# A change to a kernel

A Trainium2 kernel in raw Bass. Each change is traced through the code before it is run; then its result is given, and at the end why.

## The inputs

From the reference program:

~~~python
D_MODEL = 1024
BATCH = 1
SEQ = 512
DEPTH = 2
HEAD_DIM = 64
N_HEADS = 16
DIL_WINDOWS = (128, 512, 2048)
DIL_RATES = (1, 4, 16)
N_DIL = 3
N_KV_HEADS = 2
CMP_STRIDE = 16
CMP_LEN = 32
CMP_HIDDEN = 128
SEL_BLOCK = 64
N_SELECT = 16
SLIDE_WINDOW = 512
D_FF = 2816
Q_BLOCK = 128
ROPE_THETA = 10000.0
EPS = 1e-6
DEPTH_2 = 1
D_MIX = D_MODEL
D_LRU = D_MIX // 2
D_CONV = D_MIX - D_LRU
LRU_HEADS = 8
LRU_HEAD_DIM = D_LRU // LRU_HEADS
LRU_CONV_WIDTH = 4
LRU_C = 8.0
LRU_A_MIN = 0.9
LRU_A_MAX = 0.999
CONV_GROUPS = 8
CONV_GROUP_DIM = D_CONV // CONV_GROUPS
CONF_KERNEL = 31
PEER_HEADS = 8
PEER_N_KEYS = 128
PEER_N_EXPERTS = PEER_N_KEYS ** 2
PEER_D_QUERY = 256
PEER_HALF = PEER_D_QUERY // 2
PEER_TOPK = 16
PEER_BLOCK = 128
_drawn_inputs = setup_inputs
def setup_inputs(seed=0):
    out = dict(first_inputs(seed))
    for name, value in second_inputs(seed + 1).items():
        if name != "x":
            out[name + "_2"] = value
    return out
def setup_inputs(seed=0):
    import zlib
    import numpy as np
    out = dict(_drawn_inputs(seed))
    spreads = {}
    factors = {'a_q_gain': 6.881,
     'a_k_gain': 7.149,
     'kv_norm_g': 4.644,
     'kv_k_gain': 8.0,
     'b_q_gain': 8.0,
     'lru_b_rg_2': 36.591,
     'lru_b_ig_2': 7.661,
     'conf_norm_g_2': 13.964,
     'conf_norm_b_2': 15.289,
     'beta_lru_2': 17.473,
     'beta_conv_2': 18.682,
     'ffn_norm_g_2': 15.642,
     'final_norm_g_2': 8.694,
     'mix_norm_g_2': 2.744}
    for name, (base, spread) in spreads.items():
        noise = np.random.default_rng([zlib.crc32(name.encode()), seed]).standard_normal(out[name].shape)
        drawn = base * np.exp(spread * noise) if base else spread * noise
        out[name] = __import__('jax').numpy.asarray(drawn.astype(out[name].dtype))
    for name, factor in factors.items():
        out[name] = (out[name] * factor).astype(out[name].dtype)
    return out
~~~

## The kernel

This version passes the check below. Parts that the changes do not touch are left out, as marked.

~~~python
import concourse.bass as bass
import numpy as np
from concourse import mybir
from contextlib import ExitStack
F32 = mybir.dt.float32
F32R = mybir.dt.float32r
BF16 = mybir.dt.bfloat16
U32 = mybir.dt.uint32
ALU = mybir.AluOpType
ACT = mybir.ActivationFunctionType
AX = mybir.AxisListType
P = 128
T = 512
D = 1024
# ... lines 15 to 17 left out
HD = 64
NH = 16
# ... lines 20 to 22 left out
NB = T // P
# ... lines 24 to 39 left out
def scratch(k, ctx, name, shape, dt=F32):
    k.made += 1
    return ctx.enter_context(k.nc.sbuf_tensor(f"{name}_{k.made}", shape, dt))
# ... lines 43 to 46 left out
def two_step(eng, count, body, start=0):
# ... lines 48 to 63 left out
def split_hi(k, i, c):
    if isinstance(i, int) and i * 2 + c >= N_SLABS:
        return
    k.nc.scalar.wait_ge(k.raw_in[c % 2], 16 * (i + c // 2 + 1))
    k.nc.scalar.wait_ge(k.slab_used, 2 * i + c + 1)
    k.nc.scalar.activation(k.whi[:, c % 2, :], k.raw[:, c % 2, :], ACT.Copy).then_inc(k.hi_in, 1)
def split_lo(k, i, c):
    if isinstance(i, int) and i * 2 + c >= N_SLABS:
        return
    nc = k.nc
    nc.vector.wait_ge(k.hi_in, 2 * i + c + 1)
    nc.vector.tensor_tensor(k.wlo[:, c % 2, :], k.raw[:, c % 2, :], k.whi[:, c % 2, :].bitcast(F32),
                            ALU.subtract).then_inc(k.raw_free, 1)
# ... lines 77 to 93 left out
class Ada:
# ... lines 95 to 116 left out
        k, ve = self.k, self.k.nc.vector
# ... lines 118 to 122 left out
        k, ve = self.k, self.k.nc.vector
        ve.wait_ge(self.s["used"], 16 * i + 8 * half + 8 + self.ring)
        at = bass.ds(16 * i + 8 * (half + self.base), KT)
# ... lines 126 to 128 left out
    def gains(self, groups):
        k, ve = self.k, self.k.nc.vector
        ve.wait_ge(self.s["read"], groups)
        for g in range(self.base, self.base + groups):
# ... lines 133 to 138 left out
            sub, kind = divmod(g - 11 * l, 3)
# ... lines 140 to 218 left out
        last = k.nc.tensor.matmul(bank(k, SUM_BANK, 1, b), total[:, b * P:(b + 1) * P], k.ones[:, 0:1],
                                  start=b == 0, stop=b == NB - 1)
# ... lines 221 to 224 left out
        last = k.nc.tensor.matmul(bank(k, SUM_BANK, 1, b), ring[:, n % 2, b * P:(b + 1) * P], k.ones[:, 0:1],
                                  start=n == 0 and b == 0, stop=n == KT - 1 and b == NB - 1)
# ... lines 227 to 233 left out
    V = k.nc.vector
# ... lines 235 to 241 left out
        last = k.nc.tensor.matmul(bank(k, rb, P, b * P), k.r4[:, 1, b:b + 1].to_broadcast([P, P]), k.ident[:],
                                  start=True, stop=True)
# ... lines 244 to 251 left out
def norm_low(k, ve, stage, gain, shift, rb, permuted=False, between=None):
    V = k.nc.vector
# ... lines 254 to 274 left out
def stage_ffn(k, name, norm, gate, d=None, ada_base=None):
# ... lines 276 to 411 left out
def bank(k, b, n=T, at=0):
    return k.ps[:, b * T + at:b * T + at + n]
def heads(ap, n=8):
    return ap.rearrange("p (h d) -> p h d", h=n)
def over_heads(ap, n=8):
    return ap.unsqueeze(1).to_broadcast([P, n, ap.shape[1]])
# ... lines 418 to 421 left out
def stage_project_dilated(k, d, hf, norm, qkT, vt, mask):
    nc = k.nc
    f = FIRST["qkv"] + 18 * hf
    with ExitStack() as ctx:
        def sb(name, shape, dt=F32):
            return scratch(k, ctx, name, shape, dt)
        sq, t, a, b = (sb("dp_" + n, [P, T]) for n in ("sq", "t", "a", "b"))
        rot = sb("dp_rot", [P, NB, T])
        ss = sb("dp_ss", [P, 8])
        rinv = sb("dp_rinv", [P, 8])
        rope, gains = sb("dp_rope", [P, NB, 2, HD]), sb("dp_gains", [P, 6, HD])
        tab = sb("dp_tab", [P, NB, 2, HD])
# ... lines 434 to 460 left out
            pe.sem_inc(s["tr"], 4)
# ... lines 462 to 497 left out
            act.sem_inc(s["trc"], 4)
# ... lines 499 to 516 left out
        def _(ve):
            V = nc.vector
            ve.sem_inc(s["freed"], 4)
# ... lines 520 to 522 left out
            with ve.Fori(0, 3) as g:
                for c in range(3):
# ... lines 525 to 539 left out
                    for r in range(NB):
# ... lines 541 to 544 left out
                        V.tensor_scalar(ss[:], ss[:], 1.0 / HD, EPS, ALU.mult, ALU.add).then_inc(s["var"], 1)
# ... lines 546 to 554 left out
                        ve.wait_ge(s["tr"], n + 1)
                        V.tensor_tensor(rot[:, r, :], a[:], b[:], ALU.add).then_inc(s["rot"], 1)
                        ve.wait_ge(s["rot"], n + 1)
    k.heads += hf == 0
def stage_attend_dilated(k, d, hf, qkT, vt, mask):
    nc = k.nc
    U = 4 * NB
    with ExitStack() as ctx:
        def sb(name, shape, dt=F32):
# ... lines 564 to 570 left out
        kept = k.h[:].rearrange("p k t -> p (k t)").bitcast(F32R).rearrange("p (a k t) -> p a k t", a=2, k=4)
        s = signals(k, ctx, "da_", ("s0", "s", "max", "maxed", "neg", "exp", "w", "scaled", "tr", "copied", "pv", "pv0", "high", "o", "back"))
        blk = ctx.enter_context(nc.Block(no_gpsimd_drain=True))
        def rows(h2):
# ... lines 575 to 587 left out
        def _(pe):
            def scores(u):
# ... lines 590 to 592 left out
                for g in range(3):
                    for h2 in range(2):
                        q = qkT[rows(h2), 0, g, p, rq * P:(rq + 1) * P]
                        if g == 0:
                            to = bank(k, 2 * h2)
                            keys = qkT[rows(h2), 1, g, p, :].rearrange("p (r i m) -> p i r m", r=NB, i=NB)
                        else:
                            to = bank(k, 2 * h2 + 1, P, (g - 1) * P)
                            keys = qkT[rows(h2), 1, g, p, rq * P:(rq + 1) * P]
# ... lines 602 to 604 left out
            def turn(u, h2, half):
# ... lines 606 to 613 left out
                last.then_inc(s["tr"], 1)
# ... lines 615 to 654 left out
        def _(act):
# ... lines 656 to 660 left out
            def copies(u, h2):
                p, rq = divmod(u, NB)
                v = 2 * u + h2
                act.wait_ge(s["tr"], 2 * v + 1)
                if rq == 0 and p:
                    act.wait_ge(s["pv0"], 2 * p - 1 + h2)
                A(pt0[:, h2, 0:3, rq, :], k.ps[:, 4 * T:4 * T + 480].rearrange("p (i m) -> p i m", i=3)[:, :, 0:HD], ACT.Copy)\
                    .then_inc(s["copied"], 1)
                act.wait_ge(s["tr"], 2 * v + 2)
                A(pt0[:, h2, 3, rq, :], bank(k, 5, HD, HD), ACT.Copy).then_inc(s["copied"], 1)
                if u > 1:
                    act.wait_ge(s["pv"], v - 3)
                A(pt1[:, u % 2, h2, :], bank(k, 5, 2 * P, P), ACT.Copy).then_inc(s["copied"], 1)
            def high(p):
                act.wait_ge(s["pv0"], 2 * p + 2)
                A(out_hi(p), bank(k, 6 + p % 2), ACT.Copy).then_inc(s["high"], 1)
# ... lines 677 to 687 left out
        def _(ve):
            V = nc.vector
            def maxima(u, h2):
# ... lines 691 to 693 left out
                if u > 2:
                    ve.wait_ge(s["tr"], 2 * (v - 6) + 2)
                band = mask[:, 0:7, :].rearrange("p a m -> p (a m)").rearrange("p (i n) -> p i n", i=NB)[:, :, 96 - 32 * rq:224 - 32 * rq]
                blocks = lambda ap: ap.rearrange("p (i n) -> p i n", i=NB)
# ... lines 698 to 734 left out
def stage_out_projection(k, name, gate, permuted=False, attention=True, saved=False, lru=None):
    nc = k.nc
    f = FIRST[name]
    with ExitStack() as ctx:
# ... lines 739 to 745 left out
        def _(sp):
            if attention:
                sp.wait_ge(s["tr"], KT)
            if attention or saved:
                sp.dma_start(k.h[:].rearrange("p k t -> p (k t)"), k.h_dram).then_inc(s["h_back"], 16)
# ... lines 751 to 753 left out
        def _(pe):
            for kt in range(KT if attention else 0):
                for r in range(NB):
                    last = nc.tensor.transpose(bank(k, kt, P, r * P), o[:, r, kt * P:(kt + 1) * P], k.ident[:])
                last.then_inc(s["tr"], 1)
            if lru is not None:
                slab_ready(k, 0, f)
                for kt in (4, 5, 6, 7, 0, 1, 2, 3):
                    if kt < 4:
                        pe.wait_ge(s["lo"], kt + 1)
                    for half in range(2):
                        last = mm3(k, out(half), f % 2, kt * 256 + half * P, k.xh[:, kt, :], k.xl[:, kt, :],
                                   kt == 4, kt == 3)
                        if kt == 3:
                            last.then_inc(k.slab_used if half else s["y"], 1)
            for c in range(0 if lru is None else 1, 4):
                slab_ready(k, 0, f + c)
                for half in range(2):
# ... lines 772 to 777 left out
                    last.then_inc(k.slab_used if half else s["y"], 1)
            norm_total(k, pe, total)
        @blk.scalar
        def _(act):
            for kt in range(KT if attention else 0):
                act.wait_ge(s["tr"], kt + 1)
                nc.scalar.activation(k.xh[:, kt, :], bank(k, kt), ACT.Copy).then_inc(s["hi"], 1)
            for kt in range(0 if lru is None else 4):
                act.wait_ge(s["scaled"], kt + 1)
                nc.scalar.activation(k.xh[:, kt, :], lru[:, kt, :], ACT.Copy).then_inc(s["hi"], 1)
# ... lines 788 to 796 left out
        def _(ve):
# ... lines 798 to 812 left out
            for c in range(4):
                split_lo(k, 0, f + 1 + c)
                for half in range(2):
                    m = 2 * c + half
                    ve.wait_ge(*((k.slab_used, f + c + 3) if half else (s["y"], c + 1)))
# ... lines 818 to 845 left out
    stage_out_projection(k, "awo", gate, permuted=True, attention=False, saved=True)
def stage_shared_kv(k, d, mod):
    nc = k.nc
    f = FIRST["wkv"]
    NC = 31
    with ExitStack() as ctx:
        def sb(name, shape, dt=F32):
            return scratch(k, ctx, name, shape, dt)
        w1, w2 = sb("phi1", [P, 2, 16, P]), sb("phi2", [P, 2, HD])
        pos = sb("cmp_pos", [P, 2, 32])
        ct = sb("cmp_t", [P, 2, T])
        win = sb("cmp_win", [P, 2, 16, 2, NC])
        hid = sb("cmp_hid", [P, 4, NC])
        rope, gains = sb("kv_rope", [P, NB, 2, HD]), sb("kv_gains", [P, 3, HD])
        sq, t, a, b, rot = (sb("kv_" + n, [P, NB, 2, HD]) for n in ("sq", "t", "a", "b", "rot"))
        st = sb("kv_st", [P, 2, 8])
# ... lines 862 to 868 stand in the diff
        k2 = k.ps[0:NC, 7 * T:7 * T + 2 * HD].rearrange("p (h d) -> p h d", h=2)
        @blk.sync
        def _(sp):
            for dst, src in ((w1[:], d["phi_w1"]), (w2[:], d["phi_w2"]), (pos[:], d["cmp_pos"]),
                             (rope[:], d["rope_nat"]), (gains[:], d["gains"][:, 7:10, :])):
# ... lines 874 to 887 stand in the diff
            norm_spread(k, pe, SUM_BANK)
            slab_ready(k, 0, f)
            for kt in range(KT):
                norm_tile(k, pe, kt)
                for i in range(2):
                    last = mm3(k, bank(k, 4 + i), f % 2, kt * 256 + i * P, k.xh[:, kt, :], k.xl[:, kt, :],
                               kt == 0, kt == KT - 1)
            last.then_inc(k.slab_used, 1)
            for c in (1, 2):
                slab_ready(k, 0, f + c)
                if c == 2:
                    pe.wait_ge(s["freed"], 1)
                for r in range(NB):
                    for kt in range(KT):
# ... lines 902 to 907 stand in the diff
                    pe.wait_ge(s["win"], 1)
                    for i in range(2):
                        for l in range(16):
                            last = nc.tensor.matmul(bank(k, 6, 2 * NC, i * 64), w1[:, i, l, :],
# ... lines 912 to 936 stand in the diff
            act.wait_ge(k.slab_used, f + 3)
# ... lines 938 to 967 stand in the diff
            norm_low(k, ve, ct, mod[0], mod[1], SUM_BANK, between=lambda: split_lo(k, 0, f + 1))
            ve.wait_ge(s["const"], 80)
            ve.wait_ge(s["ct"], 1)
            blocks = ct[:].rearrange("p i (c l) -> p i l c", l=16)
            for i in range(2):
                for part in range(2):
                    for odd in range(2):
                        for h in range(2):
                            src = slice(HD * h, HD * h + HD)
                            last = V.tensor_tensor(win[HD * odd:HD * odd + HD, i, 8 * part:8 * part + 8, h, :],
                                                   blocks[src, i, odd::2, part:part + NC],
                                                   pos[src, i, 16 * part + odd:16 * part + 16:2].unsqueeze(2)
                                                   .to_broadcast([HD, 8, NC]), ALU.add)
            last.then_inc(s["win"], 1)
            split_lo(k, 0, f + 2)
            def norm(c, rows, squares, source, dest, stat, gain):
                ve.wait_ge(s["sq"], c)
                V.tensor_reduce(stat[0], squares, AX.X, ALU.add).then_inc(s["red"], 1)
                ve.wait_ge(s["red"], c)
                V.tensor_scalar(stat[0], stat[0], 1.0 / HD, EPS, ALU.mult, ALU.add).then_inc(s["var"], 1)
                ve.wait_ge(s["std"], c)
                V.reciprocal(stat[1], stat[0]).then_inc(s["rinv"], 1)
                ve.wait_ge(s["rinv"], c)
                V.tensor_tensor(dest, source, stat[1].unsqueeze(len(dest.shape) - 1).to_broadcast(list(dest.shape))
                                if len(dest.shape) == 3 else
                                stat[1].rearrange("p (r h) -> p r h", h=2).unsqueeze(3).to_broadcast(list(dest.shape)),
                                ALU.mult).then_inc(s["tn"], 1)
                ve.wait_ge(s["tn"], c)
# ... lines 996 to 1021 stand in the diff
    f = FIRST["wq"]
    with ExitStack() as ctx:
        def sb(name, shape, dt=F32):
            return scratch(k, ctx, name, shape, dt)
        sq, a, b = (sb("nq_" + n, [P, T]) for n in ("sq", "a", "b"))
        q = sb("nq_q", [P, NB, 2, T])
        gT = sb("nq_gT", [48, T])
        rope, tab = sb("nq_rope", [P, NB, 2, HD]), sb("nq_tab", [P, NB, 2, HD])
        wg, wgh, wgl = sb("nq_wg", [P, KT, 48]), sb("nq_wgh", [P, KT, 48], F32R), sb("nq_wgl", [P, KT, 48], F32R)
        gains = sb("nq_gains", [P, 1, HD])
# ... lines 1032 to 1038 stand in the diff
        @blk.sync
        def _(sp):
            for dst, src in ((rope[:], d["rope_nat"]), (gains[:], d["gains"][:, 6:7, :]), (wg[:], d["w_gate"])):
                sp.dma_start(dst, src).then_inc(s["const"], 16)
            load_slab(k, sp, 0, f + 2)
            sp.dma_start(kT[:], k.kv_dram["kT"]).then_inc(s["keys"], 16)
            sp.wait_ge(s["zero"], 4)
            sp.dma_start(kcp[:, :, 0:31], k.kv_dram["kcT"]).then_inc(s["keys"], 16)
            blocks = vz[:, HD:HD + 16 * P].rearrange("p (n a d) -> p n a d", a=2, d=HD)
            sp.dma_start(blocks[:, :, 0, :], k.kv_dram["vn"].rearrange("p i b (v d) -> p (i b v) d", d=HD)).then_inc(s["kept"], 16)
            for h in range(2):
# ... lines 1050 to 1060 stand in the diff
            nc.gpsimd.memset(vcb[:], 0.0).then_inc(s["zero"], 1)
            nc.gpsimd.memset(vz[:, 0:16 * P].rearrange("p (n a d) -> p n a d", a=2, d=HD)[:, :, 0, :], 0.0).then_inc(s["zero"], 1)
            nc.gpsimd.memset(vz[:, 16 * P:16 * P + HD], 0.0).then_inc(s["zero"], 1)
        @blk.tensor
        def _(pe):
            def transposes(c):
                for r in range(NB):
                    pe.wait_ge(s["q"], 4 * c + r + 1)
                    for i in range(2):
                        n = 8 * c + 2 * r + i
                        if n >= 4:
                            pe.wait_ge(s["trc"], n - 3)
                        for pair in range(4):
                            last = nc.tensor.transpose(bank(k, 4 + n % 4, P, pair * P),
                                                       q[:, r, i, pair * P:(pair + 1) * P], k.ident[:])
                        last.then_inc(s["tr"], 1)
            norm_spread(k, pe, SUM_BANK)
            for c in range(2):
                for part in range(2):
                    slab_ready(k, 0, f + 2 * c + part)
                    for r in range(NB):
                        if part == 0 and c == 1:
                            pe.wait_ge(s["freed"], r + 1)
# ... lines 1084 to 1092 left out
                    last.then_inc(k.slab_used, 1)
                    if part == 1 and c == 0:
                        pe.wait_ge(s["wgl"], 1)
                        out = k.ps[0:48, 4 * T:5 * T]
                        for kt in range(KT):
                            nc.tensor.matmul(out, wgh[:, kt, :], k.xh[:, kt, :], start=kt == 0, stop=False)
                            nc.tensor.matmul(out, wgh[:, kt, :], k.xl[:, kt, :], start=False, stop=False)
                            last = nc.tensor.matmul(out, wgl[:, kt, :], k.xh[:, kt, :], start=False, stop=kt == KT - 1)
                        last.then_inc(s["gates"], 1)
                    if part == 0 and c == 1:
                        pe.wait_ge(s["gT"], 1)
                        for r in range(NB):
                            last = nc.tensor.transpose(bank(k, 5, 48, 64 * r), gT[:, r * P:(r + 1) * P], k.ident[0:48, 0:48])
                        last.then_inc(s["gtr"], 1)
                        pe.wait_ge(s["gcopy"], 1)
                        transposes(0)
# ... lines 1109 to 1116 stand in the diff
                                         ACT.Copy).then_inc(s["trc"], 1)
            norm_high(k, act, q[:, 0], norm[1], lambda: split_hi(k, 0, f + 1))
            act.wait_ge(s["const"], 48)
            nc.scalar.activation(wgh[:], wg[:], ACT.Copy).then_inc(s["wgh"], 1)
            for c in range(2):
                if c == 1:
                    act.wait_ge(s["gates"], 1)
                    nc.scalar.activation(gT[:], k.ps[0:48, 4 * T:5 * T], ACT.Sigmoid).then_inc(s["gT"], 1)
                    split_hi(k, 0, f + 2 * c + 1)
                    act.wait_ge(s["gtr"], 1)
                    nc.scalar.activation(gates[:, :, 0:48], bank(k, 5, 4 * 64).rearrange("p (r n) -> p r n", r=NB)[:, :, 0:48],
                                         ACT.Copy).then_inc(s["gcopy"], 1)
                    copies(0)
                split_hi(k, 0, f + 2 * c + 2)
                if c == 0:
                    act.wait_ge(s["keys"], 32)
                    nc.scalar.activation(kc[0:HD, 0, :], kcp[:].rearrange("p v n -> p (v n)"), ACT.Copy)
                    nc.scalar.activation(kk[0:HD, 0, :], kT[:].rearrange("p b v t -> p (b v t)"), ACT.Copy).then_inc(s["keys_hi"], 1)
# ... lines 1135 to 1146 stand in the diff
            norm_low(k, ve, q[:, 0], norm[0], norm[1], SUM_BANK, between=lambda: split_lo(k, 0, f + 1))
            ve.wait_ge(s["wgh"], 1)
            V.tensor_tensor(wgl[:], wg[:], wgh[:].bitcast(F32), ALU.subtract).then_inc(s["wgl"], 1)
            V.tensor_tensor(tab[:, :, 0, :], rope[:, :, 0, :], gains[:].to_broadcast([P, NB, HD]), ALU.mult)
            V.tensor_tensor(tab[:, :, 1, 0:32], rope[:, :, 1, 0:32], gains[:, :, 32:64].to_broadcast([P, NB, 32]), ALU.mult)
            V.tensor_tensor(tab[:, :, 1, 32:64], rope[:, :, 1, 32:64], gains[:, :, 0:32].to_broadcast([P, NB, 32]), ALU.mult)\
                .then_inc(s["tab"], 1)
            for c in range(2):
                if c == 1:
                    split_lo(k, 0, f + 2 * c + 1)
                split_lo(k, 0, f + 2 * c + 2)
                if c == 0:
                    ve.wait_ge(s["keys_hi"], 1)
                    V.tensor_tensor(kc[0:HD, 1, :], kcp[:].rearrange("p v n -> p (v n)"), kc[0:HD, 0, :].bitcast(F32), ALU.subtract)
                    V.tensor_tensor(kk[0:HD, 1, :], kT[:].rearrange("p b v t -> p (b v t)"), kk[0:HD, 0, :].bitcast(F32),
                                    ALU.subtract).then_inc(s["keys_lo"], 1)
                    ve.wait_ge(s["tab"], 1)
                for r in range(NB):
# ... lines 1165 to 1171 stand in the diff
                        ve.wait_ge(s["tr"], 2 * r + 2)
                    V.tensor_tensor(heads(q[:, r, 0, :]), raw, over_heads(gains[:, 0, :]), ALU.mult)
                    rope_mul(V, raw, heads(a[:]), heads(b[:]), tab[:, r, 0, :], tab[:, r, 1, :]).then_inc(s["mul"], 1)
# ... lines 1175 to 1180 stand in the diff
            V.reciprocal(ss[:], rs[:]).then_inc(s["var"], 1)
            ve.wait_ge(s["var"], 2)
            V.tensor_scalar(rs[:], ss[:], HD ** -0.5, None, ALU.mult)
    k.heads += 1
def stage_attend_nsa(k, d, qT, gates, rs, kk, kc, vz, vcb):
    nc = k.nc
    NC, G, PAIRS = 32, 2 * NH, NH // 2
    with ExitStack() as ctx:
        def sb(name, shape, dt=F32):
            return scratch(k, ctx, name, shape, dt)
        qs = sb("na_q", [P, 4, 2, T], F32R)
        sm = sb("na_sm", [P, 4, 10 * P])
        smc = sb("na_smc", [P, 2, NB, 2, NC])
        ptc = sb("na_ptc", [2 * NC, 2, T])
        causal, mcmp = sb("na_causal", [P, T]), sb("na_cmp", [P, NB, NC])
        mx, ng, den = sb("na_mx", [P, 4, NB]), sb("na_ng", [P, 4, NB]), sb("na_den", [P, 4, NB])
# ... lines 1197 to 1236 left out
        def _(pe):
# ... lines 1238 to 1265 left out
            def turn(g, c):
# ... lines 1267 to 1274 left out
                last.then_inc(s["tr"], 1)
            def turn_c(p):
# ... lines 1277 to 1281 left out
                last.then_inc(s["tr"], 1)
# ... lines 1283 to 1300 left out
            for g in range(-4, G + 1):
                ahead, now, turned = g + 4 < G, 0 <= g < G, 0 <= g + 1 < G
# ... lines 1303 to 1330 left out
        def _(act):
            A = nc.scalar.activation
            own, _, src = queries(0)
            A(qs[own, 0, :, :], src, ACT.Copy).then_inc(s["qhi0"], 1)
# ... lines 1335 to 1344 left out
            def scale_last(g):
                at, n = span(3)
                act.wait_ge(s["w"], g + 1)
                A(sm[:, g % 4, at:at + n], sm[:, g % 4, at:at + n], ACT.Copy, scale=w[:, g % 2, 3:4]).then_inc(s["scaled3"], 1)
            def copy(g, c):
                n = chunk(g, c)
                act.wait_ge(s["tr"], n + 1)
                if g > 2:
                    act.wait_ge(s[("pv0", "pv1", "pv2")[c]], (g - 3) // 2 + 1)
                A(pt_at(g, c, 0, WIDTH[c]), bank(k, 2 + n % 4, WIDTH[c]), ACT.Copy).then_inc(s["copied"], 1)
            def copy_c(p):
                n = chunk_c(p)
                act.wait_ge(s["tr"], n + 1)
                if p > 1:
                    act.wait_ge(s["pvc"], p - 1)
                A(ptc[:, p % 2, :], k.ps[0:2 * NC, (2 + n % 4) * T:(3 + n % 4) * T], ACT.Copy).then_inc(s["copied"], 1)
            def out_high(p):
                act.wait_ge(s["pvc"], p + 1)
                act.wait_ge(s["pv2"], 2 * p + 2)
                A(k.xh[:, p, :], bank(k, 6 + p % 2), ACT.Copy).then_inc(s["xh"], 1)
# ... lines 1365 to 1383 left out
        def _(ve):
            V = nc.vector
            def maximum(g, b):
# ... lines 1387 to 1389 left out
                if b == 0 and g > 3:
                    ve.wait_ge(s["tr"], chunk(g - 4, 2) + 1)
# ... lines 1392 to 1398 left out
            def weights(g):
# ... lines 1400 to 1405 left out
                V.tensor_tensor(w[:, g % 2, :], rd[:, g % 2, :], gates[:, :, NH * (1 + i) + h], ALU.mult).then_inc(s["w"], 1)
# ... lines 1407 to 1418 left out
            def shifted_c(p):
# ... lines 1420 to 1423 left out
                if p > 1:
                    ve.wait_ge(s["tr"], chunk_c(p - 2) + 1)
                V.tensor_tensor(c, bank(k, u % 2, 2 * NB * NC).rearrange("p (b h n) -> p b h n", b=NB, h=2),
                                mcmp[:].unsqueeze(2).to_broadcast([P, NB, 2, NC]), ALU.add).then_inc(s["maxed"], 1)
                ve.wait_ge(s["maxed"], u + 1)
                flat = mc[:].rearrange("p b h -> p (b h)")
                V.tensor_reduce(flat, groups, AX.X, ALU.max).then_inc(s["cmax"], 1)
# ... lines 1431 to 1438 left out
            def scaled_c(p):
# ... lines 1440 to 1444 left out
                V.tensor_reduce(flat, groups, AX.X, ALU.add).then_inc(s["csum"], 1)
# ... lines 1446 to 1450 left out
                V.tensor_tensor(wc[:], rc[:], gates[:, :, 2 * p:2 * p + 2], ALU.mult).then_inc(s["cw"], 1)
                ve.wait_ge(s["cw"], p + 1)
                V.tensor_tensor(groups, groups, wc[:].rearrange("p b h -> p (b h)").unsqueeze(2)
                                .to_broadcast([P, 2 * NB, NC]), ALU.mult).then_inc(s["cscaled"], 1)
# ... lines 1455 to 1490 left out
def stage_nsa(k, d, norm, gate):
    nc = k.nc
    with ExitStack() as ctx:
        qT = scratch(k, ctx, "nsa_qT", [P, 2, 8, T])
        kk = scratch(k, ctx, "nsa_k", [P, 2, 2 * 2 * T], F32R)
        kc = scratch(k, ctx, "nsa_kc", [P, 2, 2 * 32], F32R)
        vz = scratch(k, ctx, "nsa_v", [P, 17 * P])
        vcb = scratch(k, ctx, "nsa_vc", [64, 2, P])
        gates = scratch(k, ctx, "nsa_gates", [P, NB, 64])
# ... lines 1500 to 1512 left out
    V = k.nc.vector
# ... lines 1514 to 1522 left out
    V = k.nc.vector
# ... lines 1524 to 1542 left out
    V = k.nc.vector
# ... lines 1544 to 1546 left out
    for n, (tap, to, at, size) in enumerate(((0, 2, 0, T - 2), (1, 1, 0, T - 1), (3, 0, 1, T - 1))):
# ... lines 1548 to 1628 left out
def stage_mixer(k, d, norm):
    nc = k.nc
    with ExitStack() as ctx:
        z = scratch(k, ctx, "mx_z", [P, 16, T])
        y = scratch(k, ctx, "mx_y", [P, 8, T])
        with ExitStack() as both:
# ... lines 1635 to 1639 left out
            rows = scratch(k, both, "cv_rows", [8, 4, P])
# ... lines 1641 to 1649 left out
def stage_branches(k, z, y, glu, acc, diag, xc, wgt, gones, rows, sel, ls, mx):
    nc = k.nc
    with ExitStack() as ctx:
# ... lines 1653 to 1660 left out
        turned = xc[0:8, 0, :]
# ... lines 1662 to 1890 left out
TD = NBD * P
ROWS = 4
# ... lines 1893 to 1904 left out
def stage_peer(k, d, norm, out):
# ... lines 1906 to 1908 left out
    PAIRS = 4 * 16 + 12 * 4
    with ExitStack() as ctx:
        def into(stack):
            return lambda name, shape, dt=F32: scratch(k, stack, name, shape, dt)
# ... lines 1913 to 1917 left out
        rows, x_tok = sb("ph_rows", [P, ROWS, D]), sb("ph_x", [P, D])
# ... lines 1919 to 1923 left out
        with ExitStack() as part:
            sb = into(part)
            keys = sb("pr_keys", [P, 16, P])
# ... lines 1927 to 1935 left out
        with ExitStack() as part:
            sb = into(part)
            g = sb("ps_g", [P, 2, P, 32])
            st = sb("ps_t", [P, 3, TD])
            a, b = sb("ps_a", [P, 4, 4, P]), sb("ps_b", [P, 4, 4, P])
            minus_i, minus_g, dist = sb("ps_mi", [P, TD]), sb("ps_mg", [P, TD]), sb("ps_dist", [P, P])
        with ExitStack() as part:
# ... lines 1943 to 1947 left out
            sq, ot, gain = sb("px_sq", [P, D]), sb("px_o", [P, 2, D]), sb("px_gain", [P, D])
# ... lines 1949 to 2054 left out
        def query(pe, i, c, n):
            slab_ready(k, i, n)
            first = isinstance(i, int)
# ... lines 2058 to 2092 left out
        def values(pe, h, j, first=False, final=False):
# ... lines 2094 to 2096 left out
            for r in ((2, 0, 1) if first else range(NBD)):
                if first and r < 2:
                    pe.wait_ge(s["ug"], 2 * (N_U - 2 + r) + 2 + 4)
                tok = slice(r * P, (r + 1) * P)
# ... lines 2101 to 2509 left out
def constants(np):
# ... lines 2511 to 2514 left out
    rope = np.stack([np.concatenate([c, c], 1), np.concatenate([-s, s], 1)], 1)
# ... lines 2516 to 2540 left out
def more_layouts(np, a):
    f = np.float32
    gains = np.concatenate([a["a_q_gain"][0], a["a_k_gain"][0], a["b_q_gain"], a["kv_k_gain"]], 0).astype(f)
    out = constants(np)
    out.update(
        gains=np.broadcast_to(gains[None], (P, 10, HD)),
        keys=np.asarray(a["peer_sub_keys_2"], f).reshape(16, P, P).transpose(2, 0, 1),
# ... lines 2548 to 2558 left out
def build(nc, d, out):
# ... lines 2560 to 2562 left out
    with ExitStack() as ctx:
        def sb(name, shape, dt=F32):
            return ctx.enter_context(nc.sbuf_tensor(name, shape, dt))
# ... lines 2566 to 2569 left out
        k.ident = sb("ident", [P, P])
# ... lines 2571 to 2579 left out
        k.ps = ctx.enter_context(nc.psum_tensor("ps", [P, 8 * T], F32))
# ... lines 2581 to 2587 left out
        k.slab_used = ctx.enter_context(nc.semaphore("slab_used"))
# ... lines 2589 to 2592 left out
        k.h_dram = nc.dram_tensor("h_dram", [P, KT * T], F32).ap()
        k.kv_dram = {n: nc.dram_tensor(f"{n}_dram", shape, F32).ap() for n, shape in (
# ... lines 2595 to 2616 left out
def layouts(np, x, c, norm_g, w_ada, b_ada, ffn_w_in, ffn_w_out, a_w_qkv, a_q_gain, a_k_gain, a_w_o, kv_norm_g,
# ... lines 2618 to 2631 left out
    def put(name, a, at=0):
# ... lines 2633 to 2660 left out
    a = dict(
        x=np.asarray(x, f)[0].T.reshape(KT, P, T).transpose(1, 0, 2),
        cols=np.concatenate([cols[n] for n in COLS], 1),
        ident=np.eye(P, dtype=f), c_rows=np.broadcast_to(np.asarray(c, f), (P, D)), w_ada=np.concatenate(ada, 0), slabs=slabs,
# ... lines 2665 to 2678 left out
~~~

## The check

Each version is built for the chip and then run in the instruction-level simulator with its race detector on. The run must end, and the outputs must be finite and agree with the reference within bounds. A version can fail by a data race, a semaphore race, a deadlock, NaN or inf, wrong values, a read of memory that it has not written, or a refusal by the build. The simulator fills memory that was never written with NaN and refuses most reads of bytes that still belong to an earlier tile.

## Change 1, to the kernel above

~~~diff
--- before.py
+++ after.py
@@ -862,7 +862,7 @@
         kT, vn = sb("nsa_kT", [HD, 2, 2, T]), sb("nsa_v", [P, 2, NB, P])
         kcT, vc = sb("nsa_kcT", [HD, 2, 31]), sb("nsa_vc", [31, 2, HD])
         s = signals(k, ctx, "kv_", ("const", "ct", "hid", "sq", "std", "kt", "win", "red", "var", "rinv", "tn", "gn", "mul", "rot",
-              "freed", "ph1", "tr", "ph2", "trc", "kc", "vc", "kept"))
+              "freed", "half", "ph1", "tr", "ph2", "trc", "kc", "vc", "kept"))
         blk = ctx.enter_context(nc.Block(no_gpsimd_drain=True))
         def tok(c0, n):
             return k.ps[:].rearrange("p (b n) -> p b n", b=8)[:, 0:NB, c0:c0 + n]
@@ -874,14 +874,14 @@
                 sp.dma_start(dst, src).then_inc(s["const"], 16)
             for c in range(3):
                 load_slab(k, sp, 0, f + 2 + c)
+            sp.wait_ge(s["vc"], 1)
+            sp.dma_start(k.kv_dram["vc"], vc[:]).then_inc(s["kept"], 16)
+            sp.wait_ge(s["kc"], 1)
+            sp.dma_start(k.kv_dram["kcT"], kcT[:]).then_inc(s["kept"], 16)
             sp.wait_ge(s["freed"], 2)
             sp.dma_start(k.kv_dram["vn"], vn[:]).then_inc(s["kept"], 16)
             sp.wait_ge(s["kt"], 4)
             sp.dma_start(k.kv_dram["kT"], kT[:]).then_inc(s["kept"], 16)
-            sp.wait_ge(s["vc"], 1)
-            sp.dma_start(k.kv_dram["vc"], vc[:]).then_inc(s["kept"], 16)
-            sp.wait_ge(s["kc"], 1)
-            sp.dma_start(k.kv_dram["kcT"], kcT[:]).then_inc(s["kept"], 16)
             sp.wait_ge(s["kept"], 64)
         @blk.tensor
         def _(pe):
@@ -902,6 +902,13 @@
                         last = mm3_moving(k, k.ps[:, r * T:r * T + 256], k.xh[:, kt, r * P:(r + 1) * P],
                                           k.xl[:, kt, r * P:(r + 1) * P], (f + c) % 2, kt * 256, 256,
                                           kt == 0, kt == KT - 1)
+                    if c == 2 and r == 1:
+                        last.then_inc(s["half"], 1)
+                        pe.wait_ge(s["gn"], 2)
+                        for h in range(2):
+                            last = nc.tensor.transpose(k.ps[0:HD, 6 * T + h * 32:6 * T + h * 32 + NC], t[0:NC, 0, h, :],
+                                                       k.ident[0:NC, 0:NC])
+                        last.then_inc(s["trc"], 1)
                 last.then_inc(k.slab_used, 1)
                 if c == 1:
                     pe.wait_ge(s["const"], 80)
@@ -912,25 +919,26 @@
                                                     win[:, i, l, :, :].rearrange("p h c -> p (h c)"),
                                                     start=l == 0, stop=l == 15)
                     last.then_inc(s["ph1"], 1)
-                pe.wait_ge(s["rot"], c)
-                if c == 2:
-                    pe.wait_ge(s["kt"], 2)
+                    pe.wait_ge(s["rot"], 1)
+                    for h in range(2):
+                        for r in range(NB):
+                            last = nc.tensor.transpose(k.ps[0:HD, (4 + h) * T + r * P:(4 + h) * T + (r + 1) * P],
+                                                       rot[:, r, h, :], k.ident[:])
+                    last.then_inc(s["tr"], 1)
+                    pe.wait_ge(s["hid"], 2)
+                    for h in range(2):
+                        for i in range(2):
+                            last = nc.tensor.matmul(k.ps[0:NC, 7 * T + (2 * i + h) * HD:7 * T + (2 * i + h + 1) * HD],
+                                                    hid[:, 2 * i + h, :], w2[:, i, :], start=True, stop=True)
+                    last.then_inc(s["ph2"], 1)
+            pe.wait_ge(s["kt"], 2)
+            for g in range(2):
+                pe.wait_ge(s["rot"], g + 2)
                 for h in range(2):
-                    for r in range(NB):
-                        last = nc.tensor.transpose(k.ps[0:HD, (4 + h) * T + r * P:(4 + h) * T + (r + 1) * P],
-                                                   rot[:, r, h, :], k.ident[:])
+                    for r in range(2):
+                        at = (4 + g) * T + (2 * h + r) * P
+                        last = nc.tensor.transpose(k.ps[0:HD, at:at + P], rot[:, 2 * g + r, h, :], k.ident[:])
                 last.then_inc(s["tr"], 1)
-            pe.wait_ge(s["hid"], 2)
-            for h in range(2):
-                for i in range(2):
-                    last = nc.tensor.matmul(k.ps[0:NC, 7 * T + (2 * i + h) * HD:7 * T + (2 * i + h + 1) * HD],
-                                            hid[:, 2 * i + h, :], w2[:, i, :], start=True, stop=True)
-            last.then_inc(s["ph2"], 1)
-            pe.wait_ge(s["gn"], 3)
-            for h in range(2):
-                last = nc.tensor.transpose(k.ps[0:HD, 6 * T + h * 32:6 * T + h * 32 + NC], t[0:NC, 0, h, :],
-                                           k.ident[0:NC, 0:NC])
-            last.then_inc(s["trc"], 1)
         @blk.scalar
         def _(act):
             norm_high(k, act, ct, mod[1], lambda: split_hi(k, 0, f + 1))
@@ -938,30 +946,36 @@
             nc.scalar.activation(ct[:], k.ps[:, 4 * T:6 * T].rearrange("p (i t) -> p i t", i=2),
                                  ACT.Copy).then_inc(s["ct"], 1)
             split_hi(k, 0, f + 2)
-            for c in (1, 2):
-                act.wait_ge(k.slab_used, f + c + 3)
-                nc.scalar.activation(sq[:].rearrange("p r h d -> p r (h d)"), tok(0, P), ACT.Square)\
-                    .then_inc(s["sq"], 1)
-                act.wait_ge(s["var"], c)
-                nc.scalar.activation(st[:, 0, :], st[:, 0, :], ACT.Sqrt).then_inc(s["std"], 1)
-                if c == 1:
-                    act.wait_ge(s["ph1"], 1)
-                    for i in range(2):
-                        nc.scalar.activation(hid[:, 2 * i:2 * i + 2, :].rearrange("p h c -> p (h c)"),
-                                             bank(k, 6, 2 * NC, i * 64), ACT.Silu).then_inc(s["hid"], 1)
-                act.wait_ge(s["tr"], c)
-                for h in range(2):
-                    nc.scalar.activation(kT[:, c - 1, h, :], k.ps[0:HD, (4 + h) * T:(5 + h) * T], ACT.Copy)\
-                        .then_inc(s["kt"], 1)
-                if c == 1:
-                    split_hi(k, 0, f + 3)
+            def std(n, rows, part):
+                act.wait_ge(s["var"], n)
+                nc.scalar.activation(st[0:rows, 0, part], st[0:rows, 0, part], ACT.Sqrt).then_inc(s["std"], 1)
+            act.wait_ge(k.slab_used, f + 4)
+            nc.scalar.activation(sq[:].rearrange("p r h d -> p r (h d)"), tok(0, P), ACT.Square).then_inc(s["sq"], 1)
+            std(1, P, slice(0, 8))
+            act.wait_ge(s["ph1"], 1)
+            for i in range(2):
+                nc.scalar.activation(hid[:, 2 * i:2 * i + 2, :].rearrange("p h c -> p (h c)"),
+                                     bank(k, 6, 2 * NC, i * 64), ACT.Silu).then_inc(s["hid"], 1)
+            act.wait_ge(s["tr"], 1)
+            for h in range(2):
+                nc.scalar.activation(kT[:, 0, h, :], k.ps[0:HD, (4 + h) * T:(5 + h) * T], ACT.Copy).then_inc(s["kt"], 1)
+            split_hi(k, 0, f + 3)
             act.wait_ge(s["ph2"], 1)
             nc.scalar.activation(sq[0:NC, 0], k2, ACT.Square).then_inc(s["sq"], 1)
-            act.wait_ge(s["var"], 3)
-            nc.scalar.activation(st[0:NC, 0, 0:2], st[0:NC, 0, 0:2], ACT.Sqrt).then_inc(s["std"], 1)
+            std(2, NC, slice(0, 2))
             act.wait_ge(s["trc"], 1)
             nc.scalar.activation(kcT[:], k.ps[0:HD, 6 * T:6 * T + 64].rearrange("p (h c) -> p h c", h=2)[:, :, 0:NC],
                                  ACT.Copy).then_inc(s["kc"], 1)
+            for g in range(2):
+                act.wait_ge(*((k.slab_used, f + 5) if g else (s["half"], 1)))
+                nc.scalar.activation(sq[:, 2 * g:2 * g + 2].rearrange("p r h d -> p r (h d)"),
+                                     tok(0, P)[:, 2 * g:2 * g + 2, :], ACT.Square).then_inc(s["sq"], 1)
+                std(3 + g, P, slice(4 * g, 4 * g + 4))
+            for g in range(2):
+                act.wait_ge(s["tr"], g + 2)
+                nc.scalar.activation(kT[:, 1, :, 2 * g * P:2 * g * P + 2 * P],
+                                     k.ps[0:HD, (4 + g) * T:(5 + g) * T].rearrange("p (h t) -> p h t", h=2),
+                                     ACT.Copy).then_inc(s["kt"], 1)
         @blk.vector
         def _(ve):
             V = nc.vector
@@ -996,26 +1010,37 @@
                 V.tensor_tensor(dest.rearrange("p r h d -> p (r h) d") if len(dest.shape) == 4 else dest,
                                 dest.rearrange("p r h d -> p (r h) d") if len(dest.shape) == 4 else dest,
                                 gain, ALU.mult).then_inc(s["gn"], 1)
-            for c in (1, 2):
-                norm(c, P, sq[:].rearrange("p r h d -> p (r h) d"),
-                     tok(0, P).rearrange("p r (h d) -> p r h d", h=2), t[:], (st[:, 0, :], st[:, 1, :]),
-                     over_heads(gains[:, c, :]))
-                V.tensor_copy(vn[:, c - 1, :, :], tok(P, P)).then_inc(s["freed"], 1)
+            def rotated(n, blocks):
+                count = blocks.stop - blocks.start
+                both = lambda ap: ap.unsqueeze(2).to_broadcast([P, count, 2, ap.shape[2]])
+                x = t[:, blocks]
+                V.tensor_tensor(a[:, blocks], x, both(rope[:, blocks, 0, :]), ALU.mult)
+                V.tensor_tensor(b[:, blocks, :, 0:32], x[:, :, :, 32:64], both(rope[:, blocks, 1, 0:32]), ALU.mult)
+                V.tensor_tensor(b[:, blocks, :, 32:64], x[:, :, :, 0:32], both(rope[:, blocks, 1, 32:64]), ALU.mult)\
+                    .then_inc(s["mul"], 1)
+                ve.wait_ge(s["mul"], n)
+                if n > 1:
+                    ve.wait_ge(s["tr"], 1)
+                V.tensor_tensor(rot[:, blocks], a[:, blocks], b[:, blocks], ALU.add).then_inc(s["rot"], 1)
+            def keys(c, n, blocks, kind):
+                part = slice(2 * blocks.start, 2 * blocks.stop)
+                norm(c, P, sq[:, blocks].rearrange("p r h d -> p (r h) d"),
+                     tok(0, P)[:, blocks].rearrange("p r (h d) -> p r h d", h=2), t[:, blocks],
+                     (st[:, 0, part], st[:, 1, part]),
+                     gains[:, kind, :].unsqueeze(1).to_broadcast([P, 2 * (blocks.stop - blocks.start), HD]))
                 ve.wait_ge(s["gn"], c)
-                both = lambda ap: ap.unsqueeze(2).to_broadcast([P, NB, 2, ap.shape[2]])
-                V.tensor_tensor(a[:], t[:], both(rope[:, :, 0, :]), ALU.mult)
-                V.tensor_tensor(b[:, :, :, 0:32], t[:, :, :, 32:64], both(rope[:, :, 1, 0:32]), ALU.mult)
-                V.tensor_tensor(b[:, :, :, 32:64], t[:, :, :, 0:32], both(rope[:, :, 1, 32:64]), ALU.mult)\
-                    .then_inc(s["mul"], 1)
-                ve.wait_ge(s["mul"], c)
-                if c == 2:
-                    ve.wait_ge(s["tr"], 1)
-                V.tensor_tensor(rot[:], a[:], b[:], ALU.add).then_inc(s["rot"], 1)
-                if c == 1:
-                    split_lo(k, 0, f + 3)
-            norm(3, NC, sq[0:NC, 0], k2, t[0:NC, 0], (st[0:NC, 0, 0:2], st[0:NC, 1, 0:2]),
+                rotated(n, blocks)
+            keys(1, 1, slice(0, NB), 1)
+            V.tensor_copy(vn[:, 0, :, :], tok(P, P)).then_inc(s["freed"], 1)
+            split_lo(k, 0, f + 3)
+            norm(2, NC, sq[0:NC, 0], k2, t[0:NC, 0], (st[0:NC, 0, 0:2], st[0:NC, 1, 0:2]),
                  gains[0:NC, 0, :].unsqueeze(1).to_broadcast([NC, 2, HD]))
             V.tensor_copy(vc[:].rearrange("p h d -> p (h d)"), k.ps[0:NC, 7 * T + P:7 * T + 2 * P]).then_inc(s["vc"], 1)
+            ve.wait_ge(s["trc"], 1)
+            keys(3, 2, slice(0, 2), 2)
+            V.tensor_copy(vn[:, 1, 0:2, :], tok(P, P)[:, 0:2])
+            keys(4, 3, slice(2, NB), 2)
+            V.tensor_copy(vn[:, 1, 2:NB, :], tok(P, P)[:, 2:NB]).then_inc(s["freed"], 1)
     k.heads += 1
 def stage_project_nsa(k, d, norm, qT, gates, rs, kk, kc, vz, vcb):
     nc = k.nc
@@ -1032,7 +1057,7 @@
         ss = sb("nq_ss", [P, NB, NH])
         kT, kcp = sb("nq_kT", [HD, 2, 2, T]), sb("nq_kcp", [HD, 2, 32])
         s = signals(k, ctx, "nq_", ("zero", "keys", "keys_hi", "keys_lo", "const", "proj", "sq", "red", "var", "std", "freed", "mul",
-              "q", "tr", "trc", "tab", "wgh", "wgl", "gates", "gT", "gtr", "gcopy", "kept"))
+              "q", "saved", "tr", "trc", "tab", "wgh", "wgl", "gates", "gT", "gtr", "gcopy", "kept"))
         blk = ctx.enter_context(nc.Block(no_gpsimd_drain=True))
         def wait_proj(eng, c, r):
             eng.wait_ge(*((s["proj"], 3 * c + r + 1) if r < 3 else (k.slab_used, f + 2 * c + 4)))
@@ -1050,11 +1075,11 @@
                 sp.dma_start(vcb[32 * h:32 * h + 31, :, HD * h:HD * h + HD], k.kv_dram["vc"]).then_inc(s["kept"], 16)
             for c in range(1, 4):
                 load_slab(k, sp, 0, f + 2 + c)
-            sp.dma_start(k.h_dram, k.h[:].rearrange("p k t -> p (k t)")).then_inc(s["kept"], 16)
+            sp.dma_start(k.h_dram, k.h[:].rearrange("p k t -> p (k t)")).then_inc(s["saved"], 16)
             sp.wait_ge(s["keys_lo"], 1)
             sp.dma_start(kk[HD:P].bitcast(F32), kk[0:HD].bitcast(F32)).then_inc(s["kept"], 16)
             sp.dma_start(kc[HD:P].bitcast(F32), kc[0:HD].bitcast(F32)).then_inc(s["kept"], 16)
-            sp.wait_ge(s["kept"], 96)
+            sp.wait_ge(s["kept"], 80)
         @blk.gpsimd
         def _(gp):
             nc.gpsimd.memset(kcp[:], 0.0).then_inc(s["zero"], 1)
@@ -1109,8 +1134,8 @@
             transposes(1)
         @blk.scalar
         def _(act):
-            def copies(c):
-                for n in range(8 * c, 8 * c + 8):
+            def copies(c, count=8, first=0):
+                for n in range(8 * c + first, 8 * c + first + count):
                     r, i = divmod(n - 8 * c, 2)
                     act.wait_ge(s["tr"], n + 1)
                     nc.scalar.activation(qT[:, i, 4 * c:4 * c + 4, r * P:(r + 1) * P], heads(bank(k, 4 + n % 4), 4),
@@ -1135,12 +1160,15 @@
                 for r in range(NB):
                     n = 4 * c + r
                     wait_proj(act, c, r)
-                    if n:
+                    if c == 1:
+                        act.wait_ge(s["saved"], 16)
+                    elif n:
                         act.wait_ge(s["red"], n)
-                    nc.scalar.activation(sq[:], bank(k, r), ACT.Square).then_inc(s["sq"], 1)
+                    nc.scalar.activation(k.h[:, r, :] if c else sq[:], bank(k, r), ACT.Square).then_inc(s["sq"], 1)
+            copies(1, 6)
             act.wait_ge(s["var"], 1)
             nc.scalar.activation(rs[:], ss[:], ACT.Sqrt).then_inc(s["std"], 1)
-            copies(1)
+            copies(1, 2, 6)
         @blk.vector
         def _(ve):
             V = nc.vector
@@ -1165,7 +1193,8 @@
                     n = 4 * c + r
                     raw = heads(bank(k, r))
                     ve.wait_ge(s["sq"], n + 1)
-                    V.tensor_reduce(ss[:, r, 8 * c:8 * c + 8], heads(sq[:]), AX.X, ALU.add).then_inc(s["red"], 1)
+                    if c == 0:
+                        V.tensor_reduce(ss[:, r, 0:8], heads(sq[:]), AX.X, ALU.add).then_inc(s["red"], 1)
                     if n:
                         ve.wait_ge(s["q"], n)
                     if c == 1:
@@ -1175,6 +1204,8 @@
                     ve.wait_ge(s["mul"], n + 1)
                     ve.sem_inc(s["freed"], 1)
                     V.tensor_tensor(q[:, r, 1, :], a[:], b[:], ALU.add).then_inc(s["q"], 1)
+            for r in range(NB):
+                V.tensor_reduce(ss[:, r, 8:16], heads(k.h[:, r, :]), AX.X, ALU.add).then_inc(s["red"], 1)
             ve.wait_ge(s["red"], 8)
             V.tensor_scalar(ss[:], ss[:], 1.0 / HD, EPS, ALU.mult, ALU.add).then_inc(s["var"], 1)
             ve.wait_ge(s["std"], 1)
~~~

### Trace

1. The diff, in order.
- kv: adds semaphore `half`.
- kv sync: the `vc` and `kcT` stores move before `vn` and `kT`.
- kv tensor: adds `half` and the compressed-key transposes (bank 6) after r=1 of c=2; key transposes and `ph2` (bank 7) move into c=1; the last key transposes split by g, banks 4 and 5.
- kv scalar: unrolled; new `std`; squares and `kT` copies by halves.
- kv vector: `rotated` and `keys`; the compressed norm becomes number 2; `vn` copies by halves.
- nq: adds `saved`; the `h` store signals it; final `kept` 96 to 80; `copies` takes count/first; c=1 squares go to `k.h`; c=1 reductions move after the loop.

2. Slab counts. `split_hi` waits `slab_used` at slab+1 for a two-deep ring, so slab f done reads f+3, f+1 reads f+4, f+2 reads f+5. Scalar waits f+4 for the first projection and f+5 for g=1, which match. `split_hi(f+3)` asks f+4, already passed.

3. kv c=1 by hand. PE: projection, `ph1`, `rot` 1, eight transposes into banks 4 and 5, `tr` 1, `hid` 2, `ph2`. Scalar: square (`sq` 1), `var` 1, sqrt, `ph1`, two Silu (`hid` 2), `tr` 1, two copies (`kt` 2), `split_hi(f+3)`, `ph2`. Vector: `keys(1,1,...)` to `rot` 1, `freed` 1, `split_lo(f+3)`. `rot` 1 needs only `sq` 1 and `std` 1, both ahead of scalar's `tr` wait. No cycle. Banks 4 and 5 still held `ct` sources earlier; vector passed `ct` 1 before `rot` 1, so they are free.

4. Does the mid-loop wait deadlock? PE at c=2 needs `freed` 1, runs r=0,1, then `wait_ge(s["gn"], 2)`. Vector's norm(2) needs `sq` 2, which scalar issues after `ph2`, finished in c=1. `std(2, ...)` needs `var` 2 from vector. gn reaches 2, PE transposes, `trc` 1. Vector's `ve.wait_ge(s["trc"], 1)` stands after norm(2) and the vc copy, so nothing PE needs is behind it. `last.then_inc(s["half"], 1)` is attached before `last` is reassigned; after r=3 `last` is the projection again, so `slab_used` lands on the right instruction.

5. Overwrites. `t[0:NC, 0]` is read by those transposes; `keys(3,...)` rewrites `t[:, 0:2]` after `trc` 1. `sq[0:NC,0]` is reduced by vector before `var` 2; scalar passes `std(2)` before rewriting `sq[:,0:2]`. `st` columns are 0:8, 0:2, 0:4, 4:8; each sqrt sits between `var` n and `std` n. `rot[:,0:2]` is rewritten after `tr` 1, when all four old blocks are transposed; `rot[:,2:4]` during g=0's transposes is disjoint. `a` and `b` belong to vector alone, with the `mul` wait (1, 2, 3) before each add.

6. Banks at the half split. After `half`, scalar and then vector read banks 0 and 1 while PE writes 2 and 3, or 4: different banks. Vector's source read waits `sq` 3, so it follows scalar's square of the same banks; banks 2 and 3 are read by scalar after f+5 and by vector after `sq` 4. While scalar squares banks 2 and 3, vector can still be copying `tok(P, P)[:, 0:2]` from banks 0 and 1: no shared bank. Bank 7 is squared before vector's norm reads it, by `sq` 2. Bank 6 was last read by Silu, closed by `hid` 2. The PSUM page's rule about opening a second group in a bank does not bite: each group in bank 6 closes before the next one there opens.

7. Final transposes. `kt` 2 frees banks 4 and 5. g=0 waits `rot` 2, g=1 `rot` 3. Offset `(2 * h + r) * P` is read as h=2 by 256 columns and stored at `2 * g * P`, giving token block 2g+r. Scalar reads bank 4 while PE writes bank 5. `kt` becomes 3 and 4, which meets sync's 4.

8. Shapes in `keys`. For two blocks: squares [P,4,64], statistic [P,4], source and dest [P,2,2,64], the statistic rearranged to [P,2,2] and broadcast, gains [P,4,64]. Kinds 1 and 2 repeat the old c. For norm(2), dest is 3-D as before. `both` gives [P,count,2,64] and [P,count,2,32]. Consistent.

9. Sync in kv: `vc`, `kc`, `freed` 2, `kt` 4. None needs an earlier store. The first half `vn` copy has no increment; it precedes `keys(4,...)` and the increment-carrying copy on the same Vector queue, strict FIFO in the Trainium skill's TensorE page, and that engine's waits on its own later results stand between them. Four stores give `kept` 64.

10. nq `kept`: `vn` one, `vcb` two, `kk` one, `kc` one: five, 80. The sixth moved to `saved`. Sync no longer waits for it, but scalar does, `act.wait_ge(s["saved"], 16)`, before the block can end.

11. Can `saved` deadlock? The `h` store is issued after `load_slab` of f+5, whose raw buffer was last slab f+3's, freed by `split_lo(f+3)` at vector's c=1 start. Scalar issues `split_hi(f+3)` before its c=1 squares, and vector reaches c=1 after q 4 of c=0, needing only `sq` 1..4. Scalar's `copies(0)` and `split_hi(f+4)` depend on PE and c=0 results. The store is free of scalar's wait. The helper body of `load_slab` is left out; its ring wait is inferred from `raw_free`.

12. Is `k.h` dead when c=1 writes it? The norms read it before the projections; scalar passed `red` 3, so vector's norm is past. The store's read is closed by `saved` 16. Afterwards `h` is to come back by `sp.dma_start(k.h[:]..., k.h_dram)` in the out projection; attend_nsa's use of it is in omitted lines, and the existing save points to scratch use there.

13. Reductions. c=0: `red` 1..4, the first three guarding `sq`. c=1: four distinct `k.h[:, r, :]`, `sq` 5..8 all waited in the loop, then `red` 5..8 and the wait for 8. Dropping scalar's `red` wait at c=1 is safe because no slot is reused. Bank r is read by vector after its own square; scalar is then on bank r+1.

14. `copies(1, 6)` takes n=8..13, then `var` 1, then n=14,15. PE at n=14 needs `trc` 11, supplied by n=8..10; n=15 needs 12. Vector's path to `var` needs no c=1 `trc`. `divmod(n - 8 * c, 2)` keeps r and i right.

15. Weighing: no fault met. The riskiest new access is the square into `k.h`, closed by `act.wait_ge(s["saved"], 16)`; next is the reuse of `t`, closed by `ve.wait_ge(s["trc"], 1)`. What remains is hidden use of `k.h` and two more semaphores. The forecast is a pass.

Verdict before the run: it passes the check (chance of passing: 88 in 100).

### Result

The version passed the check. It also gave the right result on a Trainium2 chip.

## Why change 1 passed

A near version failed with a data race:

~~~text
PsumBankConflict: PSUM bank conflict (core 0): PE WRITE(ps) and the earlier Activation READ(ps) both use PSUM bank 4, partitions 0-31, and nothing orders them: the earlier instruction is Activation instruction #696 and engine PE is only synchronized with Activation instructions through #695.
Prior Instruction I-9979 : ACT Activation wait:S[kv_tr]>=2 out=[dt.float32@nsa_kT_63_set+1024:[[2048, 64], [1, 256]]] in=[dt.float32@ps_set+2048:[[4096, 64], [1, 256]], 0, 1, 0] func=ActivationFunctionType.Copy  update:S[kv_kt]++1
[cut]
~~~

From that version to this one (the hunks that bear on the fault; one other is left out):

~~~diff
--- before.py
+++ after.py
@@ -881,15 +881,9 @@
             sp.wait_ge(s["freed"], 2)
             sp.dma_start(k.kv_dram["vn"], vn[:]).then_inc(s["kept"], 16)
-            sp.wait_ge(s["kt"], 6)
+            sp.wait_ge(s["kt"], 4)
             sp.dma_start(k.kv_dram["kT"], kT[:]).then_inc(s["kept"], 16)
             sp.wait_ge(s["kept"], 64)
         @blk.tensor
         def _(pe):
-            def turned(blocks):
-                for h in range(2):
-                    for r in blocks:
-                        last = nc.tensor.transpose(k.ps[0:HD, (4 + h) * T + r * P:(4 + h) * T + (r + 1) * P],
-                                                   rot[:, r, h, :], k.ident[:])
-                last.then_inc(s["tr"], 1)
             norm_spread(k, pe, SUM_BANK)
             slab_ready(k, 0, f)
@@ -937,5 +935,9 @@
             for g in range(2):
                 pe.wait_ge(s["rot"], g + 2)
-                turned(range(2 * g, 2 * g + 2))
+                for h in range(2):
+                    for r in range(2):
+                        at = (4 + g) * T + (2 * h + r) * P
+                        last = nc.tensor.transpose(k.ps[0:HD, at:at + P], rot[:, 2 * g + r, h, :], k.ident[:])
+                last.then_inc(s["tr"], 1)
         @blk.scalar
         def _(act):
@@ -972,8 +974,7 @@
             for g in range(2):
                 act.wait_ge(s["tr"], g + 2)
-                for h in range(2):
-                    at = (4 + h) * T + 2 * g * P
-                    nc.scalar.activation(kT[:, 1, h, 2 * g * P:2 * g * P + 2 * P], k.ps[0:HD, at:at + 2 * P], ACT.Copy)\
-                        .then_inc(s["kt"], 1)
+                nc.scalar.activation(kT[:, 1, :, 2 * g * P:2 * g * P + 2 * P],
+                                     k.ps[0:HD, (4 + g) * T:(5 + g) * T].rearrange("p (h t) -> p h t", h=2),
+                                     ACT.Copy).then_inc(s["kt"], 1)
         @blk.vector
         def _(ve):
~~~

The easiest place to break was the half-split key transposes. In the near version, `turned(range(2 * g, 2 * g + 2))` wrote at `(4 + h) * T + r * P`, so each half touched both banks 4 and 5. The g=1 transposes waited for `rot` 3, but not for scalar's copy of g=0.

The message names a PE write against an Activation read of bank 4. The read waits `kv_tr` 2 and starts at element 2048, which is 4*512. It writes 256 elements from offset 1024 of `kT`, so it is the g=0, h=0 copy. The PE instruction is not printed; it is likely a g=1, h=0 transpose. Instruction #695 is likely the last square root, reached through `rot` 3, which does not cover #696.

The passing version uses `at = (4 + g) * T + (2 * h + r) * P`. Half 0 is all in bank 4 and half 1 all in bank 5, and one copy per half reads `(4 + g) * T:(5 + g) * T`. `pe.wait_ge(s["kt"], 2)` covers the earlier readers of both banks.

The rule is that different engines need an order for one bank and quadrant even at disjoint columns. The message gives the bank, the partitions and the missing order; it does not print the columns of the PE write. That disjoint columns of one bank and quadrant still collide is what the Trainium skill's page on PSUM states.

The trace in hindsight. The forecast was right. Step 7 decided it: "Scalar reads bank 4 while PE writes bank 5".

Step 11 is false in "needing only `sq` 1..4": before c=1 vector also waits `wgh` 1, `keys_hi` 1, `tab` 1, its own `mul` and `q`, and the splits' `hi_in`. Its "after `q` 4" holds only as program order: the last `q` wait before c=1 is for 3. None of these needs the `h` store.

Step 3 is false in the same way in "needs only `sq` 1 and `std` 1": before `rot` 1 vector also waits for its own `red`, `rinv`, `tn`, `gn` and `mul` 1, and earlier for `const` 80, `ct` 1 and the splits' `hi_in`. None of these needs scalar's `tr` wait to pass.

Step 4 is too wide in "nothing PE needs is behind it": `rot` 2 and `rot` 3, which PE needs for the last transposes, are behind vector's `trc` wait. PE increments `trc` before it waits for them, so there is still no cycle.

Step 13 is false in "scalar is then on bank r+1": with no `red` wait at c=1, scalar may be further on, and after r=3 it goes to `copies(1, 6)`. It still never returns to bank r there.

Step 11's ring wait and step 12's later use of `k.h` rested on left-out lines; the simulator pass and the correct chip result settle both only for the runs made.

To carry over. When a PSUM evacuation is split so that one half is copied while the other is written, check that each half has its own bank or its own quadrants, or that the writer waits for the copy; disjoint columns of one bank and quadrant are not enough.
